# A change to a kernel

A Trainium2 kernel in Tile. Each change is traced through the code before it is run; then its result is given, and at the end why.

## The inputs

From the reference program:

~~~python
D_MODEL = 2048
BATCH = 1
SEQ = 256
DEPTH = 2
D_ATTN = D_MODEL
D_SSM = D_MODEL
D_MIX = D_ATTN + D_SSM
HEAD_DIM = 128
N_HEADS_ATTN = D_ATTN // HEAD_DIM
N_KV_GROUPS = 2
HEADS_PER_GROUP = N_HEADS_ATTN // N_KV_GROUPS
KV_WIDTH = N_KV_GROUPS * HEAD_DIM
CMP_BLOCK = 32
CMP_STRIDE = 16
CMP_RATIO = CMP_BLOCK // CMP_STRIDE
CMP_HIDDEN = 256
SLC_BLOCK = 64
N_SELECT = 16
WINDOW = 512
Q_BLOCK = 128
ROPE_THETA = 10000.0
NEG_INF = -1e30
SEL_FORCED = 1e4
SSM_HEAD_DIM = 64
N_HEADS_SSM = D_SSM // SSM_HEAD_DIM
N_SSM_GROUPS = 8
SSM_HEADS_PER_GROUP = N_HEADS_SSM // N_SSM_GROUPS
D_STATE = 128
CONV_WIDTH = 4
CONV_DIM = D_SSM + 2 * N_SSM_GROUPS * D_STATE
SSD_CHUNK = 256
PROJ_WIDTHS = (D_ATTN, KV_WIDTH, KV_WIDTH, KV_WIDTH, KV_WIDTH, KV_WIDTH, KV_WIDTH,
               3 * N_HEADS_ATTN, D_ATTN, CONV_DIM, N_HEADS_SSM, D_SSM)
D_PROJ = sum(PROJ_WIDTHS)
POS_OFFSET_MAX = 4096
kernel_name = "hymba_nsa_mamba2_hybrid"
_first_inputs = setup_inputs
~~~

The reference program's inputs, by name, type and shape:

~~~text
x: float32 [1, 256, 2048]
positions: int32 [1, 256]
norm_w: float32 [2, 2048]
w_in: float32 [2, 2048, 11856]
cmp_pe_k: float32 [2, 32, 128]
cmp_w1_k: float32 [2, 32, 128, 256]
cmp_w2_k: float32 [2, 256, 128]
cmp_pe_v: float32 [2, 32, 128]
cmp_w1_v: float32 [2, 32, 128, 256]
cmp_w2_v: float32 [2, 256, 128]
conv_w: float32 [2, 4, 4096]
conv_b: float32 [2, 4096]
dt_bias: float32 [2, 32]
a_log: float32 [2, 32]
d_skip: float32 [2, 32]
norm_attn_w: float32 [2, 2048]
norm_ssm_w: float32 [2, 2048]
w_out: float32 [2, 4096, 2048]
final_norm_w: float32 [2048]
~~~

## The kernel

This version passes the check below.

~~~python
from contextlib import ExitStack
import numpy as np
import concourse.bacc as bacc
import concourse.bass as bass
import concourse.tile as tile
from concourse import mybir
from concourse._compat import with_exitstack
from concourse.bass_utils import run_bass_kernel_spmd
F32 = mybir.dt.float32
F32R = mybir.dt.float32r
I32 = mybir.dt.int32
AF = mybir.ActivationFunctionType
OP = mybir.AluOpType
SEQ, DM, DEPTH = 256, 2048, 2
NK = DM // 128
EPS = 1e-6
NEG = -1e30
O_Q, O_KC, O_VC, O_KS, O_VS, O_KW, O_VW = 0, 2048, 2304, 2560, 2816, 3072, 3328
O_GATE, O_ZA, O_X, O_B, O_C, O_DT, O_ZS = 3584, 3632, 5680, 7728, 8752, 9776, 9808
P_NW, P_CW, P_CB, P_DS, P_NA, P_NS = 0, 16, 144, 176, 192, 208
P_PE, P_DTB, P_AL, P_FN, NP_ = 224, 288, 320, 352, 368
C_ID, C_MK, C_M2, C_CM, C_RV, C_I4, C_IF, C_SG, NC_ = 0, 128, 512, 768, 800, 801, 833, 834, 835
NF = 4
WARM = (1, 2, 1, 1, 1, 1, 1, 0)
WAITS = [1, 0, 0, 4, 0, 2, 0, 0, 0, 2, 0, 2, 0, 0, 0, 1, 1, 2, 0, 0, 0, 1, 1, 0, 3, 3, 2, 2, 0, 2, 1, 1, 2, 1, 0, 1, 1, 1, 1, 4, 3, 1, 1, 3, 4, 0, 1, 0, 0, 4, 4, 2, 2, 0, 1, 2, 0, 2, 2, 0, 1, 1, 1, 3]
EN = 3
ROPE, SINW = 37, 2
W1S, W1N, W1B = 8, 2, 4
def coltiles():
    t = [("gd", 0)]
    for g in range(8):
        t += [("C", g), ("B", g), ("x", 2 * g), ("x", 2 * g + 1), ("z", 2 * g), ("z", 2 * g + 1)]
    t += [("kc", 0), ("kc", 1), ("vc", 0), ("vc", 1)]
    t += [("q", 0), ("q", 1), ("ks", 0), ("kw", 0), ("ks", 1), ("kw", 1)]
    t += [("vs", 0), ("vw", 0), ("vs", 1), ("vw", 1)]
    for p in range(8):
        if p < 7:
            t += [("q", 2 * p + 2), ("q", 2 * p + 3)]
        t += [("za", 2 * p), ("za", 2 * p + 1)]
    return t
COL0 = {"C": O_C, "B": O_B, "x": O_X, "z": O_ZS, "kc": O_KC, "vc": O_VC, "ks": O_KS,
        "kw": O_KW, "vs": O_VS, "vw": O_VW, "q": O_Q, "za": O_ZA}
def items():
    out = []
    n = 0
    s = None
    tiles = coltiles()
    out += [("p",) + t + (hf,) for hf in range(2) for t in tiles[:NF]]
    for kind, i in tiles[NF:]:
        for hf in range(2):
            out.append(("p", kind, i, hf))
            if kind == "kc" and s is None:
                s = 0
            if s is not None:
                s += 1
                while n < 32 and s >= W1S and n < (s - W1S + W1N) // W1N * W1B:
                    out.append(("w", n // 16, n % 16))
                    n += 1
    tail = out[-4:]
    del out[-4:]
    for half in range(2):
        for d in range(NK):
            out += [("o", d, 2 - 2 * half, half), ("o", d, 3 - 2 * half, half)]
            if half == 0 and d == 1:
                out += tail
    return out
ITEMS = items()
WITEMS = [it for it in ITEMS if it[0] != "w"]
NS = len(WITEMS)
NW1 = 32
@with_exitstack
def body(ctx: ExitStack, tc: tile.TileContext, wst, w1, xin, pos, w2, par, con, y):
    nc = tc.nc
    ACT, DVE, PE, POOL = nc.scalar, nc.vector, nc.tensor, nc.gpsimd
    RS, RA = 5, 1
    FIRST = ((0, 256), (256, 512), (512, 1024))
    NR, NH, NL, LH, LL = 5, 4, 4, 2, 2
    pp = ctx.enter_context(tc.tile_pool(name="pp", bufs=1))
    qq = ctx.enter_context(tc.tile_pool(name="qq", bufs=1, space=bass.MemoryType.PSUM))
    dd = ctx.enter_context(tc.tile_pool(name="dd", bufs=1, space=bass.MemoryType.DRAM))
    ctx.enter_context(tc.manual_schedule())
    cnt = [0]
    def sb(shape, tag, dt=F32, bufs=1):
        cnt[0] += 1
        return pp.tile(shape, dt, tag=tag, name=f"{tag}_{cnt[0]}", bufs=bufs)
    def pst(tag, shape=(128, 512), bufs=1):
        cnt[0] += 1
        return qq.tile(list(shape), F32, tag=tag, name=f"p{tag}_{cnt[0]}", bufs=bufs)
    def W(k):
        for _ in range(WAITS[k]):
            yield
    table = [None]
    def act(out, in_, f=AF.Copy, **kw):
        if f in (AF.Ln, AF.Exp) and table[0] != AF.Exp:
            ACT.preload_act_table_set("natural_log_exp_and_others")
            table[0] = AF.Exp
        elif f in (AF.Silu, AF.Sin):
            table[0] = f
        ACT.activation(out, in_, f, **kw)
    def tt(out, a, b, op):
        DVE.tensor_tensor(out, a, b, op=op)
    def stt(out, a, s, b, op0, op1):
        DVE.scalar_tensor_tensor(out, a, s, b, op0=op0, op1=op1)
    def f(ap):
        return ap.bitcast(F32)
    def lo(out, full, hi):
        tt(out, full, f(hi), OP.subtract)
    def mm(out, lhsT, rhs, start, stop):
        PE.matmul(out, lhsT, rhs, start=start, stop=stop, skip_group_check=True)
    def mm3(out, ah, al, bh, bl, start, stop):
        mm(out, ah, bh, start, False)
        mm(out, ah, bl, False, False)
        mm(out, al, bh, False, stop)
    raw, hi_t, lo_t = {}, {}, {}
    state = {"dma": 0, "hi": 0, "lo": 0}
    def pump_dma():
        while state["dma"] < min(state["lo"] + NR, DEPTH * NS):
            d = state["dma"]
            raw[d] = sb([128, 1024], "wr", bufs=NR)
            nc.sync.dma_start(raw[d], wst[d])
            state["dma"] += 1
    def split(i, part=1024):
        while state["hi"] < min(i + LH + 1, DEPTH * NS):
            j = state["hi"]
            state["hi"] += 1
            hi_t[j] = sb([128, 1024], "wh", F32R, bufs=NH)
            for c in range(0, 1024, part):
                act(hi_t[j][:, c:c + part], raw[j][:, c:c + part])
        while state["lo"] < min(i + LL + 1, DEPTH * NS):
            j = state["lo"]
            state["lo"] += 1
            lo_t[j] = sb([128, 1024], "wl", F32R, bufs=NL)
            for c in range(0, 1024, part):
                lo(lo_t[j][:, c:c + part], raw[j][:, c:c + part], hi_t[j][:, c:c + part])
            pump_dma()
    xw = sb([128, NK + NK * SEQ], "xT")
    nw0 = xw[:, 0:NK]
    xT = xw[:, NK:].rearrange("p (a b) -> p a b", a=NK)
    cst = sb([128, NC_], "con")
    prm = sb([128, NP_], "par")
    attn = sb([128, NK, SEQ], "att")
    reg = attn.rearrange("p a b -> p (a b)")
    posi = sb([128, SEQ], "sin").bitcast(I32)
    def pump_one():
        d = state["dma"]
        raw[d] = sb([128, 1024], "wr", bufs=NR)
        nc.sync.dma_start(raw[d], wst[d])
        state["dma"] += 1
    def load_x(a, b):
        c = NK + SEQ * a if a else 0
        nc.sync.dma_start(xw[:, c:NK + SEQ * b], xin[:, c:NK + SEQ * b])
    raw[0] = sb([128, 1024], "wr", bufs=NR)
    state["dma"] = 1
    for a, b in FIRST:
        nc.scalar.dma_start(raw[0][:, a:b], wst[0][:, a:b])
    load_x(0, 1)
    load_x(1, 4)
    load_x(4, 8)
    pump_one()
    pump_one()
    load_x(8, 12)
    pump_one()
    load_x(12, 16)
    pump_one()
    nc.sync.dma_start(prm, par[0])
    nc.sync.dma_start(cst, con)
    pump_dma()
    ident = cst[:, C_ID:C_ID + 128]
    mk3 = cst[:, C_MK:C_MK + 384]
    ones = cst[:, C_MK + 128:C_MK + 256]
    tri = cst[:, C_MK:C_MK + 128]
    m2 = cst[:, C_M2:C_M2 + 256].rearrange("p (a b) -> p a b", a=2)
    cm = cst[:, C_CM:C_CM + 32].rearrange("p (a b) -> p a b", a=2)
    rv = cst[:, C_RV:C_RV + 1]
    i4 = cst[:, C_I4:C_I4 + 32]
    eps = sb([128, 1], "eps")
    DVE.memset(eps, EPS)
    ACT.preload_act_table_set("natural_log_exp_and_others")
    table[0] = AF.Exp
    sq = [None]
    cosT = sb([128, SEQ], "cos")
    sinT = [None]
    def rope_tables():
        for _ in range(ROPE):
            yield
        x, r = (sb([128, 512], "V", bufs=4) for _ in range(2))
        ang, n, r = x[:, 0:256], x[:, 256:512], r[:, 0:256]
        DVE.tensor_copy(ang, posi)
        sinT[0] = sn = sb([128, SEQ], "sin")
        yield
        DVE.tensor_scalar(ang, ang, cst[:, C_IF:C_IF + 1], None, op0=OP.mult)
        yield
        MG = 12582912.0
        DVE.tensor_scalar(n, ang, float(np.float32(1 / (2 * np.pi))), MG, op0=OP.mult, op1=OP.add)
        yield
        DVE.tensor_scalar(n, n, -MG, None, op0=OP.add)
        yield
        rest = 2 * np.pi
        parts = []
        for bits in (7, 12, 12, 24):
            e = np.floor(np.log2(abs(rest)))
            q = 2.0 ** (e - bits + 1)
            c = np.round(rest / q) * q if bits < 24 else float(np.float32(rest))
            parts.append(float(c))
            rest -= c
        src = ang
        for c in parts:
            stt(r, n, -c, src, OP.mult, OP.add)
            src = r
            yield
        PI = float(np.nextafter(np.float32(np.pi), np.float32(0)))
        DVE.tensor_scalar(r, r, PI, -PI, op0=OP.min, op1=OP.max)
        for _ in range(SINW):
            yield
        act(sn, r, AF.Sin)
        act(ang, r, AF.Sin, scale=0.5)
        yield
        tt(ang, ang, ang, OP.mult)
        yield
        DVE.tensor_scalar(cosT, ang, -2.0, 1.0, op0=OP.mult, op1=OP.add)
        yield
        DVE.tensor_scalar(sn, sn, cst[:, C_SG:C_SG + 1], None, op0=OP.mult)
    one = sb([128, 1], "one", F32R)
    onr = one.to_broadcast([128, 128])
    KT = [sb([128, 2, 2, 272], f"KT{g}", F32R) for g in range(2)]
    VC = [sb([96, 2, 128], f"VC{g}", F32R) for g in range(2)]
    PC = [None]
    for t in KT:
        POOL.memset(f(t[:, :, 0, 256:272]), 0.0)
    hd = sb([128, 2, 128], "hd")
    POOL.memset(hd, 0.0)
    hg = hd.rearrange("p b (g n) -> p b g n", g=2)
    cs = sb([128, 2, 32], "cs")
    dts = sb([128, 2, 32], "dts")
    gates = sb([128, 2, 48], "gates")
    def rms(srcs, n, v, y0, end=False, on=None, w=None):
        ps = pst("t", bufs=2)
        for j, a in enumerate(srcs):
            mm(ps[:, :256], ones if on is None else on, a, j == 0, j == len(srcs) - 1)
        yield from W(w[0]) if w else (None,)
        act(y0, ps[:, :256], AF.Ln, scale=1.0 / n, bias=eps)
        act(y0, y0, AF.Exp, scale=-0.5)
        if end:
            DVE.tensor_scalar(v, ps[:, :256], 1.0 / n, EPS, op0=OP.mult, op1=OP.add)
        else:
            act(v, ps[:, :256], AF.Identity, scale=1.0 / n, bias=eps)
        yield from W(w[1]) if w else (None,)
        stt(v, v, -0.5, y0, OP.mult, OP.mult)
        tt(v, v, y0, OP.mult)
        stt(v, v, 1.5, y0, OP.add, OP.mult)
    def sumsq(x_ap, first):
        if first:
            sq[0] = sb([128, 256], "SQ")
            act(sq[0], x_ap, AF.Square)
        else:
            t = sb([128, 256], "ev")
            act(t, x_ap, AF.Square)
            POOL.tensor_tensor(sq[0], sq[0], t, op=OP.add)
    sides = []
    pending = []
    def tick():
        for s in list(sides):
            try:
                next(s)
            except StopIteration:
                sides.remove(s)
    def after(fn):
        pending.append(fn)
    rr = [None]
    def rmul(dst):
        POOL.tensor_tensor(dst, dst, rr[0], op=OP.mult)
    def evac(ps, dst, mul=True):
        t = sb([128, 256], "ev")
        act(t, ps[:, 256:512])
        tt(dst, ps[:, :256], t, OP.add)
        if mul:
            rmul(dst)
    def scaled(src, wcol, dst):
        act(dst[:, :256], src, scale=wcol)
        stt(dst[:, 256:], src, wcol, f(dst[:, :256]), OP.mult, OP.subtract)
    def rope(u, c, s):
        n = u.shape[-1]
        t = sb([128, 256], "rt")
        t = t[:, :n] if len(u.shape) == 2 else t[:, :u.shape[1] * n].rearrange("p (a b) -> p a b", b=n)
        tt(t[0:64], u[64:128], s[64:128], OP.mult)
        tt(t[64:128], u[0:64], s[0:64], OP.mult)
        tt(u, u, c, OP.mult)
        tt(u, u, t, OP.add)
    wz = sb([128, 512], "za", F32R)
    DVE.memset(f(wz), 0.0)
    pz = pst("b2", (128, 1024))[:, 0:512]
    for _ in range(6):
        mm(pz, wz[:, 0:128], wz, True, True)
    h = [None] * NK
    def make_h(a, b):
        for k in range(a, b):
            h[k] = sb([128, 512], f"h{k}", F32R)
            scaled(xT[:, k], nw0[:, k:k + 1], h[k])
    state["hi"] = state["lo"] = 1
    hi_t[0] = sb([128, 1024], "wh", F32R, bufs=NH)
    lo_t[0] = sb([128, 1024], "wl", F32R, bufs=NL)
    for j, (a, b) in enumerate(FIRST):
        make_h((0, 1, 2)[j], (1, 2, 4)[j])
        act(hi_t[0][:, a:b], raw[0][:, a:b])
        lo(lo_t[0][:, a:b], raw[0][:, a:b], hi_t[0][:, a:b])
    make_h(4, 8)
    split(1 - LH)
    nc.gpsimd.dma_start(posi, bass.AP(tensor=pos.tensor, offset=pos.offset, ap=[[0, 128], [1, SEQ]]))
    xf = xT.rearrange("p a b -> p (a b)")
    def square(c):
        act(reg[:, c:c + 1024], xf[:, c:c + 1024], AF.Square)
    def first_slots(slot):
        if slot < 2:
            make_h(8 + 4 * slot, 12 + 4 * slot)
            square(1024 * slot)
        elif slot == 2:
            square(2048)
            tt(reg[:, 0:1024], reg[:, 0:1024], reg[:, 1024:2048], OP.add)
        elif slot == 3:
            square(3072)
            tt(reg[:, 0:1024], reg[:, 0:1024], reg[:, 2048:3072], OP.add)
        elif slot == 4:
            tt(reg[:, 0:1024], reg[:, 0:1024], reg[:, 3072:4096], OP.add)
            tt(reg[:, 0:512], reg[:, 0:512], reg[:, 512:1024], OP.add)
    sqs = [reg[:, 0:256], reg[:, 256:512]]
    for L in range(DEPTH):
        hn, sn = "hs"[L % 2], "sh"[L % 2]
        nxt = [None] * NK
        ms = [None] * NK
        V = [[None] * 2 for _ in range(2)]
        C = {}
        w1t = []
        def pump_w1(n):
            while len(w1t) < min(n, NW1):
                t = sb([128, 2, 256], "V", bufs=4)
                nc.sync.dma_start(t, w1[L * NW1 + len(w1t)])
                w1t.append(t)
        def gd_side(G):
            while not rr:
                yield
            rmul(G)
            if L == 0:
                act(one, ones[:, 0:1])
            yield from W(27)
            if L == 0:
                sides.append(rope_tables())
            yield from W(28)
            ps = pst("t", bufs=2).rearrange("p (a b) -> p a b", a=4)
            for b in range(2):
                PE.transpose(ps[:, b, :], G[:, b * 128:b * 128 + 128], ident)
            yield from W(29)
            x, e, z, q = (reg[:, 3584 + 64 * j:3648 + 64 * j].rearrange("p (a b) -> p a b", a=2) for j in range(4))
            ea = reg[:, 3840:3872]
            tt(x, ps[:, 0:2, 64:96], prm[:, None, P_DTB:P_DTB + 32].to_broadcast([128, 2, 32]), OP.add)
            act(gates, ps[:, 0:2, 0:48], AF.Exp, scale=-1.0)
            stt(e, x, -1.0, x, OP.mult, OP.max)
            yield from W(30)
            act(e, e, AF.Exp, scale=-1.0)
            act(ea, prm[:, P_AL:P_AL + 32], AF.Exp)
            yield from W(31)
            DVE.tensor_scalar(z, e, 2.0, None, op0=OP.add)
            DVE.reciprocal(z, z)
            tt(z, z, e, OP.mult)
            tt(e, z, z, OP.mult)
            DVE.tensor_scalar(q, e, 1.0 / 15, None, op0=OP.mult)
            yield from W(32)
            for k in (13, 11, 9, 7, 5, 3):
                stt(q, q, 1.0 / k, e, OP.add, OP.mult)
            yield from W(33)
            stt(q, q, 1.0, z, OP.add, OP.mult)
            DVE.tensor_scalar(q, q, 2.0, None, op0=OP.mult)
            stt(dts, x, 0.0, q, OP.max, OP.add)
            stt(z, dts, -1.0, ea[:, None, :].to_broadcast([128, 2, 32]), OP.mult, OP.mult)
            yield from W(34)
            yield from W(35)
            ps = pst("t", bufs=2)
            mm(ps[0:32, 0:256], z[:, 0, :], mk3[:, 0:256], True, False)
            mm(ps[0:32, 128:256], z[:, 1, :], tri, False, True)
            yield from W(36)
            cT = sb([128, 256], "rt")[0:32]
            act(cT, ps[0:32, :256])
            cum = C["cum"] = dd.tile([32, 256], F32, tag="cum", name=f"cum_{L}", bufs=2)
            nc.sync.dma_start(cum, cT)
            yield from W(37)
            ps = pst("t", bufs=2)
            for b in range(2):
                PE.transpose(ps[:, b * 32:b * 32 + 32], cT[:, b * 128:b * 128 + 128], ident[0:32, 0:32])
            yield from W(38)
            DVE.tensor_copy(cs, ps[:, 0:64].rearrange("p (a b) -> p a b", a=2))
            C["gd"] = 1
            yield from W(39)
            yield from W(40)
            DVE.tensor_scalar(gates, gates, 1.0, None, op0=OP.add)
            DVE.reciprocal(gates, gates)
            gv = gates.rearrange("p a (h b) -> p a h b", b=3)
            DVE.tensor_scalar(gv[:, 0, :, 0], gv[:, 0, :, 0], rv, None, op0=OP.mult)
        def conv_side(U, dst, ct):
            while not rr:
                yield
            rmul(U)
            yield from W(41)
            while C.get("conv") == slot:
                yield
            C["conv"] = slot
            w = prm[:, P_CW + 4 * ct:P_CW + 4 * ct + 4]
            act(dst, U, AF.Identity, scale=w[:, 3:4], bias=prm[:, P_CB + ct:P_CB + ct + 1])
            yield from W(42)
            for tap in (2, 1, 0):
                s = 3 - tap
                stt(dst[:, s:], U[:, :256 - s], w[:, tap:tap + 1], dst[:, s:], OP.mult, OP.add)
        def spread_side(g):
            while "cum" not in C:
                yield
            E = C["E", g] = sb([128, 1536], "B", bufs=2).rearrange("p (h l) -> p h l", h=4)
            cum = C["cum"]
            for to, a, b in ((0, 0, 256), (256, 128, 256)):
                src = bass.AP(tensor=cum.tensor, offset=cum.offset + 1024 * g + a,
                              ap=[[0, 128], [256, 4], [1, b - a]])
                nc.sync.dma_start(E[:, :, to:to + b - a], src)
        def ssm_side(g, CV):
            yield from W(0)
            act(CV, CV, AF.Silu)
            yield from W(1)
            while C.get("py", g - 1) < g - 1:
                yield
            bh = sb([128, 2, 256], "Q", F32R, bufs=2)
            act(bh, CV[:, 0:2])
            yield from W(2)
            bl = sb([128, 2, 256], "Q", F32R, bufs=2)
            POOL.tensor_tensor(bl, CV[:, 0:2], f(bh), op=OP.subtract)
            yield from W(3)
            cb = pst("b1")
            for c in (0, 128):
                mm3(cb[:, 2 * c:256 + c], bh[:, 1, c:c + 128], bl[:, 1, c:c + 128], bh[:, 0, c:], bl[:, 0, c:],
                    True, True)
            px = pst("t", bufs=2).rearrange("p (b c) -> p b c", b=2)
            for b in range(2):
                for c in range(2):
                    PE.transpose(px[:, b, c * 128:c * 128 + 128], CV[:, 2 + c, b * 128:b * 128 + 128], ident)
            yield from W(4)
            while "gd" not in C:
                yield
            E = C["E", g]
            cbm = reg[:, 1536:1920]
            tt(cbm, cb[:, :384], mk3, OP.mult)
            xdt = reg[:, 2048:2560].rearrange("p (b h c) -> p b h c", b=2, h=4)
            tt(xdt, px.rearrange("p b (h c) -> p b h c", h=4),
               dts[:, :, 4 * g:4 * g + 4, None].to_broadcast([128, 2, 4, 64]), OP.mult)
            yield from W(5)
            for hh in range(4):
                c = 4 * g + hh
                act(E[:, hh, 0:256], E[:, hh, 0:256], AF.Relu, scale=-1.0, bias=cs[:, 0, c:c + 1])
                act(E[:, hh, 256:384], E[:, hh, 256:384], AF.Relu, scale=-1.0, bias=cs[:, 1, c:c + 1])
                if hh < 3:
                    yield from W(6 + hh)
            yield from W(9)
            act(E, E, AF.Exp, scale=-1.0)
            yield from W(10)
            tt(E[:, 0:EN], E[:, 0:EN], cbm[:, None, :].to_broadcast([128, EN, 384]), OP.mult)
            for hh in range(EN, 4):
                POOL.tensor_tensor(E[:, hh], E[:, hh], cbm, op=OP.mult)
            yield from W(11)
            py = pst("o").rearrange("p (c l) -> p c l", c=2)
            for c in range(2):
                for j in range(2):
                    mm(py[64 * j:64 * j + 64, c], xdt[:, 0, 2 * c + j], E[:, 2 * c + j, 0:256], True, False)
                for j in range(2):
                    mm(py[64 * j:64 * j + 64, c, 128:256], xdt[:, 1, 2 * c + j], E[:, 2 * c + j, 256:384],
                       False, True)
            C["py"] = g
            yield from W(16)
            while C.get("a", g - 1) < g - 1:
                yield
            a = reg[:, 2560:3072].rearrange("p (c l) -> p c l", c=2)
            for c in range(2):
                stt(a[:, c], CV[:, 2 + c], prm[:, P_DS + 2 * g + c:P_DS + 2 * g + c + 1], py[:, c],
                    OP.mult, OP.add)
            tt(a, a, CV[:, 4:6], OP.mult)
            C["cv"] = g
            yield from W(17)
            s = reg[:, 3072:3584].rearrange("p (c l) -> p c l", c=2)
            act(s, a, AF.Square)
            yield from W(18)
            POOL.tensor_tensor(s[:, 0], s[:, 0], s[:, 1], op=OP.add)
            yield from W(19)
            for k in (2 * g, 2 * g + 1):
                ms[k] = sb([128, 512], f"{sn}{k}", F32R)
            sh, sl = ms[2 * g][:, 0:256], ms[2 * g][:, 256:512]
            act(sh, s[:, 0])
            yield from W(20)
            POOL.tensor_tensor(sl, s[:, 0], f(sh), op=OP.subtract)
            yield from W(21)
            m = reg[:, 3584:4096].rearrange("p (c l) -> p c l", c=2)
            r = s[:, 1]
            yield from rms([sh, sl], 256, r, m[:, 1], on=onr, w=(22, 23))
            yield from W(24)
            for c in range(2):
                k = 2 * g + c
                stt(m[:, c], a[:, c], prm[:, P_NS + k:P_NS + k + 1], r, OP.mult, OP.mult)
            yield from W(25)
            for c in range(2):
                k = 2 * g + c
                act(ms[k][:, :256], m[:, c])
            yield from W(26)
            for c in range(2):
                k = 2 * g + c
                lo(ms[k][:, 256:], m[:, c], ms[k][:, :256])
            C["a"] = g
        def build_U(u, g, kv):
            U = C["U", kv]
            pe = prm[:, P_PE + 32 * kv:P_PE + 32 * kv + 32]
            yield from W(43)
            DVE.tensor_copy(U[:, 16:32, g, 15], pe[:, 16:32])
            v = u.rearrange("p (c i) -> p i c", i=16)
            for r in range(2):
                n = 16 - r
                tt(U[:, r * 16:r * 16 + 16, g, 0:n], v[:, :, r:16],
                   pe[:, r * 16:r * 16 + 16, None].to_broadcast([128, 16, n]), OP.add)
        def cmp_side(kv, acc):
            s = sb([128, 256], "uu", bufs=3)
            act(s, acc[:, :256])
            yield from W(44)
            yield from W(45)
            ps = pst("t", bufs=2)
            for b in range(2):
                mm(ps[:, b * 32:b * 32 + 32], s[:, b * 128:b * 128 + 128], i4, True, True)
            yield from W(46)
            for c in (0, 48):
                act(hg[:, :, :, c:c + 16], ps[:, 0:64].rearrange("p (b g n) -> p b g n", b=2, g=2), AF.Silu)
            yield from W(47)
            yield from W(48)
            wc = C["w2"][:, 2 * kv:2 * kv + 2]
            ps = pst("t", bufs=2)
            if kv == 0:
                for b in range(2):
                    mm(ps[:, 0:32], wc[:, b], hg[:, b, :, 0:16], b == 0, b == 1)
                yield from W(49)
                u = C["U", 0][:, 0]
                act(u, ps[:, 0:32].rearrange("p (a b) -> p a b", a=2))
                bc = [t[:, None, 31::16].to_broadcast([128, 2, 15]) for t in (cosT, sinT[0])]
                rope(u[:, :, 0:15], bc[0], bc[1])
                yield from W(50)
                for g in range(2):
                    act(KT[g][:, 0, 0, 256:271], u[:, g, 0:15])
                    lo(KT[g][:, 1, 0, 256:271], u[:, g, 0:15], KT[g][:, 0, 0, 256:271])
                C["kcmp"] = 1
            else:
                for g in range(2):
                    for b in range(2):
                        mm(ps[0:64, 128 * g:128 * g + 128], hg[:, b, g], wc[:, b], b == 0, b == 1)
                yield from W(51)
                for g in range(2):
                    for t in range(2):
                        for r in (0, 32):
                            act(VC[g][r:r + 32, t], ps[32 * t:32 * t + 32, 128 * g:128 * g + 128])
                yield from W(52)
                for g in range(2):
                    for t in range(2):
                        lo(VC[g][64:96, t], ps[32 * t:32 * t + 32, 128 * g:128 * g + 128], VC[g][0:32, t])
                C["vcmp"] = 1
        def k_side(u, g, b):
            yield from W(53)
            rope(u, cosT, sinT[0])
            yield from W(54)
            u = u.rearrange("p (a b) -> p a b", a=2)
            c = slice(128 * b, 128 * b + 128)
            act(KT[g][:, 0, :, c], u)
            yield from W(55)
            lo(KT[g][:, 1, :, c], u, KT[g][:, 0, :, c])
            C["nk"] = C.get("nk", 0) + 1
        def v_side(u, g, b):
            yield from W(56)
            yield from W(57)
            V[g][b] = sb([128, 2, 2, 128], "V", F32R, bufs=4)
            ps = pst("t", bufs=2)
            for t in range(2):
                PE.transpose(ps[:, t * 128:t * 128 + 128], u[:, t * 128:t * 128 + 128], ident)
            yield from W(58)
            p3 = ps[:, 0:256].rearrange("p (a b) -> p a b", a=2)
            act(V[g][b][:, :, 0], p3)
            yield from W(59)
            lo(V[g][b][:, :, 1], p3, V[g][b][:, :, 0])
            C["nv"] = C.get("nv", 0) + 1
        def q_side(u, i):
            yield from W(60)
            while C["py"] < 7:
                yield
            Q = C["Q", i] = sb([128, 2, 256], "Q", F32R, bufs=2)
            rope(u, cosT, sinT[0])
            yield from W(61)
            act(Q[:, 0], u)
            yield from W(62)
            lo(Q[:, 1], u, Q[:, 0])
            if i % 2:
                sides.append(att_side(i // 2, (C["Q", i - 1], Q)))
        SC = -float(128 ** -0.5)
        def att_side(p, Q):
            g = p // 4
            kt = KT[g]
            while "w1v" not in C:
                yield
            A = sb([128, 1600], "A")
            S = A[:, 64:1600].rearrange("p (h c) -> p h c", h=2)
            Sc = A[:, 0:64].rearrange("p (h t n) -> p h t n", h=2, t=2)
            nm = sb([128, 2, 2, 3], "nm", bufs=2)
            sm = sb([128, 2, 2, 3], "sm", bufs=2)
            def scores(hh):
                s0 = pst("b1")
                for i, (a, b) in enumerate(((0, 0), (0, 1), (1, 0))):
                    mm(s0[:, :272], Q[hh][:, a, 0:128], kt[:, b, 0, :], i == 0, i == 2)
                s1 = pst("b2", (128, 1024))
                for i, (a, b) in enumerate(((0, 0), (0, 1), (1, 0))):
                    mm(s1[:, 0:272], Q[hh][:, a, 128:256], kt[:, b, 0, :], i == 0, i == 2)
                    mm(s1[:, 512:768], Q[hh][:, a, 128:256], kt[:, b, 1, 0:256], i == 0, i == 2)
                return s0, s1.rearrange("p (a b) -> p a b", a=2)
            def views(hh):
                s = S[:, hh]
                return [s[:, 0:128], s[:, 128:256], Sc[:, hh, 0],
                        s[:, 256:512].rearrange("p (a b) -> p a b", a=2),
                        s[:, 512:768].rearrange("p (a b) -> p a b", a=2), Sc[:, hh, 1]]
            def ttr(o, i, m, acc):
                DVE.tensor_tensor_reduce(out=o, in0=i, in1=m, op0=OP.add, op1=OP.min, scale=SC,
                                         scalar=3e38, accum_out=acc)
            def masked(hh, s0, s1):
                v = views(hh)
                ins = [(s0[:, 0:128], m2[:, 1]), (s0[:, 128:256], m2[:, 1]), (s0[:, 256:272], cm[:, 0]),
                       (s1[:, :, 0:128], m2), (s1[:, :, 128:256], m2), (s1[:, 0, 256:272], cm[:, 1])]
                for j, (i, m) in enumerate(ins):
                    ttr(v[j], i, m, nm[:, hh, j // 3, j % 3:j % 3 + 1])
            def expo(hh):
                v = views(hh)
                for j in range(6):
                    act(v[j], v[j], AF.Exp, scale=-1.0, bias=nm[:, hh, j // 3, j % 3:j % 3 + 1],
                        accum_out=sm[:, hh, j // 3, j % 3:j % 3 + 1])
            while "kcmp" not in C or C["nk"] < 4:
                yield
            s = scores(0)
            yield
            masked(0, *s)
            yield
            s = scores(1)
            expo(0)
            yield
            masked(1, *s)
            yield
            expo(1)
            yield
            DVE.reciprocal(sm, sm)
            gp = gates.rearrange("p a (h b) -> p h a b", b=3)[:, 2 * p:2 * p + 2]
            perm = (1, 2, 0)
            for j in range(3):
                tt(sm[:, :, :, j], sm[:, :, :, j], gp[:, :, :, perm[j]], OP.mult)
            w = S[:, :, 0:256].rearrange("p h (k c) -> p h k c", k=2)
            tt(w, w, sm[:, :, 0, 0:2, None].to_broadcast([128, 2, 2, 128]), OP.mult)
            for hh in range(2):
                for k in range(2):
                    w = S[:, hh, 256 + 256 * k:512 + 256 * k]
                    act(w, w, scale=sm[:, hh, 1, k:k + 1])
            tt(Sc, Sc, sm[:, :, :, 2:3].to_broadcast([128, 2, 2, 16]), OP.mult)
            yield
            while C.get("nv", 0) < 4 or "vcmp" not in C:
                yield
            PH = sb([128, 1536], "B", F32R, bufs=2)
            PL = sb([128, 1536], "B", F32R, bufs=2)
            pts = []
            for k in range(2):
                pt = pst("t", bufs=2)
                for hh in range(2):
                    PE.transpose(pt[:, hh * 256:hh * 256 + 128], S[:, hh, 128 * k:128 * k + 128], ident)
                    PE.transpose(pt[:, hh * 256 + 128:hh * 256 + 256],
                                 S[:, hh, 256 + 256 * k:384 + 256 * k], ident)
                pts.append(pt)
            yield
            for k in range(2):
                act(PH[:, 512 * k:512 * k + 512], pts[k])
            yield
            for k in range(2):
                c = slice(512 * k, 512 * k + 512)
                lo(PL[:, c], pts[k], PH[:, c])
            yield
            pt = pst("t", bufs=2)
            for k in range(2):
                for hh in range(2):
                    PE.transpose(pt[:, k * 256 + hh * 128:k * 256 + hh * 128 + 128],
                                 S[:, hh, 384 + 256 * k:512 + 256 * k], ident)
            pk = pst("t", bufs=2)
            PE.transpose(pk[0:64, 0:128], A[:, 0:64], ident)
            yield
            c = slice(1024, 1536)
            act(PH[:, c], pt)
            pcc = PC[0]
            for hh in range(2):
                for r in (0, 64):
                    act(pcc[r:r + 32, 128 * hh:128 * hh + 128], pk[32 * hh:32 * hh + 32, 0:128])
            yield
            lo(PL[:, c], pt, PH[:, c])
            for hh in range(2):
                q = slice(128 * hh, 128 * hh + 128)
                lo(pcc[32:64, q], pk[32 * hh:32 * hh + 32, 0:128], pcc[0:32, q])
            yield
            o = pst("o")
            for k in range(2):
                vv = V[g][k]
                c = slice(512 * k, 512 * k + 512)
                mm3(o, vv[:, 0, 0], vv[:, 0, 1], PH[:, c], PL[:, c], k == 0, False)
            o2 = o.rearrange("p (h q) -> p h q", h=2)
            for t in range(2):
                mm(o2[:, :, 128 * t:128 * t + 128], VC[g][:, t], pcc.rearrange("p (h q) -> p h q", h=2), False, False)
            o2 = o2[:, :, 128:256]
            for k in range(2):
                vv = V[g][k]
                c = slice(1024 + 256 * k, 1280 + 256 * k)
                hv = PH[:, c].rearrange("p (h q) -> p h q", h=2)
                lv = PL[:, c].rearrange("p (h q) -> p h q", h=2)
                mm3(o2, vv[:, 1, 0], vv[:, 1, 1], hv, lv, False, k == 1)
            yield
            a = reg[:, 512 * p:512 * p + 512]
            while ("zs", p) not in C:
                yield
            za = C["za", p]
            tt(a, o, za, OP.mult)
            POOL.tensor_tensor(za, a, a, op=OP.mult)
            if p == 0:
                sq[0] = sb([128, 256], "SQ")
                POOL.tensor_tensor(sq[0], za[:, 0:256], za[:, 256:512], op=OP.add)
            else:
                for j in range(2):
                    POOL.tensor_tensor(sq[0], sq[0], za[:, 256 * j:256 * j + 256], op=OP.add)
            if p == 7:
                yield
                r = sb([128, 256], "uu", bufs=3)
                yield from rms([sq[0]], DM, r, sb([128, 256], "uu", bufs=3))
                yield
                for k in range(NK + 2):
                    if k < NK:
                        stt(attn[:, k], attn[:, k], prm[:, P_NA + k:P_NA + k + 1], r, OP.mult, OP.mult)
                    if 0 < k <= NK:
                        ma[k - 1] = sb([128, 512], f"{hn}{k - 1}", F32R)
                        act(ma[k - 1][:, :256], attn[:, k - 1])
                    if k > 1:
                        lo(ma[k - 2][:, 256:], attn[:, k - 2], ma[k - 2][:, :256])
                    yield
                if L + 1 < DEPTH:
                    C["prm"] = sb([128, NP_], "par")
                    nc.gpsimd.dma_start(C["prm"], par[L + 1])
        ma = [None] * NK
        def on_coltile(kind, i, ps):
            if kind == "gd":
                G = sb([128, 512], "za")[:, 0:256]
                evac(ps, G, False)
                sides.append(gd_side(G))
            elif kind in ("C", "B", "x"):
                g = i // 2 if kind == "x" else i
                if kind == "x":
                    assert C.get("cv", -1) >= g - 2
                if kind == "C":
                    if g % 2:
                        t = reg[:, 0:1536]
                    else:
                        if g == 0:
                            C["A"] = sb([128, 1600], "A")
                        t = C["A"][:, 0:1536]
                    C["CV"] = t.rearrange("p (a b) -> p a b", a=6)
                U = sb([128, 256], "uu", bufs=3)
                evac(ps, U, False)
                ct = {"C": 24 + i, "B": 16 + i, "x": i}[kind]
                s = {"C": 0, "B": 1, "x": 2 + i % 2}[kind]
                sides.append(conv_side(U, C["CV"][:, s], ct))
            elif kind == "z":
                evac(ps, C["CV"][:, 4 + i % 2])
                if i % 2:
                    sides.append(ssm_side(i // 2, C["CV"]))
                else:
                    sides.append(spread_side(i // 2))
            elif kind in ("kc", "vc"):
                if i == 0 and kind == "kc":
                    C["w2"] = sb([128, 4, 128], "za")
                    nc.gpsimd.dma_start(C["w2"], w2[L])
                    pump_w1(4)
                    for j, X in ((1, sb([128, 1600], "A")), (0, sb([128, 1536], "B", bufs=2))):
                        C["U", j] = X[:, 0:1024].rearrange("p (r g n) -> p r g n", r=32, g=2)
                u = sb([128, 256], "uu", bufs=3)
                evac(ps, u)
                sides.append(build_U(u, i, int(kind == "vc")))
            elif kind in ("ks", "kw", "vs", "vw"):
                u = sb([128, 256], "uu", bufs=3)
                evac(ps, u)
                sides.append((k_side if kind[0] == "k" else v_side)(u, i, int(kind[1] == "w")))
            elif kind == "q":
                if i == 0:
                    PC[0] = sb([96, 256], "PC", F32R)
                u = sb([128, 256], "uu", bufs=3)
                evac(ps, u)
                sides.append(q_side(u, i))
            elif kind == "za":
                if i % 2 == 0:
                    C["za", i // 2] = sb([128, 512], "za")
                z = C["za", i // 2]
                evac(ps, z[:, 256 * (i % 2):256 * (i % 2) + 256])
                if i % 2:
                    def zs(z=z, p=i // 2):
                        yield from W(63)
                        act(z, z, AF.Silu)
                        C["zs", p] = 1
                    sides.append(zs())
        slot = -1
        acc_of = {}
        for it in ITEMS:
            if it[0] == "w":
                kv, j = it[1], it[2]
                if j == 0:
                    C["acc"] = pst("b2", (128, 1024)) if kv == 0 else pst("o")
                acc = C["acc"]
                U = C["U", kv].rearrange("p r g n -> p r (g n)")
                rw = w1t[16 * kv + j]
                for m in range(2):
                    q = 2 * (j % 2) + m
                    mm(acc[32 * q:32 * q + 32, 0:256], U[:, 2 * j + m], rw[:, m], j < 2, j > 13)
                pump_w1(16 * kv + j + 5)
                if j == 15:
                    sides.append(cmp_side(kv, acc))
                    if kv:
                        C["w1v"] = 1
                continue
            slot += 1
            i = L * NS + slot
            if it[0] == "p":
                first, last = it[3] == 0, it[3] == 1
                src = h[8 * it[3]:8 * it[3] + 8]
            else:
                d, kq = it[1:3]
                first, last = kq % 2 == 0, kq % 2 == 1
                src = ms[8 * kq - 16:8 * kq - 8] if kq >= 2 else ma[8 * kq:8 * kq + 8]
            if first:
                acc_of[it[1:3] if it[0] == "p" else d] = (
                    pst("o") if slot == 1 else pst("b1") if slot == 3 else pst("pj", bufs=2))
            ps = acc_of[it[1:3] if it[0] == "p" else d]
            wh = hi_t[i].rearrange("p (k c) -> p k c", k=8)
            wl = lo_t[i].rearrange("p (k c) -> p k c", k=8)
            final = i == DEPTH * NS - 1
            n = 8 if final else 2 if it[0] == "p" and (L or slot) else 1
            for a in range(0, 8, n):
                for k in range(a, a + n):
                    mm(ps, wh[:, k], src[k], first and k == 0, False)
                for k in range(a, a + n):
                    mm(ps[:, 0:256], wl[:, k], src[k][:, 0:256], False, last and k == 7)
                if L == 0 and slot == 0:
                    for _ in range(WARM[a]):
                        mm(pz, wz[:, 0:128], wz, True, True)
            if slot == 3:
                for fn in pending:
                    fn()
                pending[:] = []
            split(i)
            if slot == 0:
                rr[:] = []
                rt_ = sb([128, 256], "rr")
                rgen = rms(sqs, DM, rt_, sb([128, 256], "uu", bufs=3))
            if L == 0:
                first_slots(slot)
            if slot == (0 if L else RS):
                next(rgen)
            if slot == (1 if L else RS + RA):
                next(rgen)
            if slot == (1 if L else RS + RA + 1):
                for _ in rgen:
                    pass
                rr.append(rt_)
            todo, pending[:] = list(pending), []
            for fn in todo:
                fn()
            tick()
            if last:
                if it[0] == "p":
                    after(lambda kind=it[1], j=it[2], ps=ps: on_coltile(kind, j, ps))
                else:
                    def fin(d=it[1], half=it[3], ps=ps):
                        tt(xT[:, d], xT[:, d], ps[:, 256:512], OP.add)
                        tt(xT[:, d], xT[:, d], ps[:, 0:256], OP.add)
                        if not half:
                            return
                        if d < NK - 1:
                            sumsq(xT[:, d], d == 0)
                        else:
                            t = sb([128, 256], "ev")
                            act(t, xT[:, d], AF.Square)
                            C["sqs"] = [sq[0], t]
                        if L + 1 < DEPTH:
                            nxt[d] = sb([128, 512], f"{sn}{d}", F32R)
                            scaled(xT[:, d], C["prm"][:, P_NW + d:P_NW + d + 1], nxt[d])
                        else:
                            act(xT[:, d], xT[:, d], scale=prm[:, P_FN + d:P_FN + d + 1])
                    after(fin)
        for fn in pending:
            fn()
        pending[:] = []
        while sides:
            tick()
        h, sqs = nxt, C["sqs"]
        if L + 1 < DEPTH:
            prm = C["prm"]
    r = sb([128, 256], "rr")
    for _ in rms(sqs, DM, r, sb([128, 256], "uu", bufs=3), True):
        pass
    for c, n in ((0, 1), (1, 1), (2, 2), (4, 2), (6, 2), (8, 2), (10, 2), (12, 2), (14, 2)):
        eng = POOL if c in (4, 10) else DVE
        x2 = xT[:, c:c + n]
        eng.tensor_tensor(x2, x2, r[:, None, :].to_broadcast([128, n, 256]), op=OP.mult)
        nc.sync.dma_start(y[:, c:c + n], x2)
def constants():
    c = np.zeros((128, NC_), np.float32)
    i = np.arange(128)
    tri = (i[:, None] <= i[None, :]).astype(np.float32)
    c[:, C_ID:C_ID + 128] = np.eye(128)
    c[:, C_MK:C_MK + 128] = tri
    c[:, C_MK + 128:C_MK + 256] = 1.0
    c[:, C_MK + 256:C_MK + 384] = tri
    c[:, C_M2 + 128:C_M2 + 256] = np.where(i[None, :] <= i[:, None], 0.0, NEG)
    for b in range(2):
        t = i + 128 * b
        n = np.arange(16)
        ok = (16 * n[None, :] + 31 <= t[:, None]) & (n[None, :] < 15)
        c[:, C_CM + 16 * b:C_CM + 16 * b + 16] = np.where(ok, 0.0, NEG)
    c[:, C_RV] = i >= 31
    for r in range(128):
        c[r, C_I4 + r % 32] = 1.0
    c[:, C_IF] = np.tile((10000.0 ** (-np.arange(64, dtype=np.float64) / 64)).astype(np.float32), 2)
    c[:, C_SG] = np.where(i < 64, 1.0, -1.0)
    return c
def pack_weights(w_in, w_out):
    out = np.empty((DEPTH * NS, 128, 1024), np.float32)
    for l in range(DEPTH):
        wi = w_in[l].reshape(2, 8, 128, -1)
        wo = w_out[l].reshape(4, 8, 128, -1)
        for n, it in enumerate(WITEMS):
            d3 = out[l * NS + n].reshape(128, 8, 128)
            if it[0] == "p":
                kind, i, hf = it[1:]
                if kind == "gd":
                    d3[:] = 0.0
                    d3[:, :, 0:48] = wi[hf][:, :, O_GATE:O_GATE + 48].transpose(1, 0, 2)
                    d3[:, :, 64:96] = wi[hf][:, :, O_DT:O_DT + 32].transpose(1, 0, 2)
                else:
                    c = COL0[kind] + 128 * i
                    d3[:] = wi[hf][:, :, c:c + 128].transpose(1, 0, 2)
            else:
                d, kq = it[1], it[2]
                d3[:] = wo[kq][:, :, 128 * d:128 * d + 128].transpose(1, 0, 2)
    return out
def pack_w1(w1k, w1v):
    w = np.stack([w1k, w1v], 1).reshape(DEPTH * NW1, 2, 128, 256)
    return np.ascontiguousarray(w.transpose(0, 2, 1, 3))
def cols(v):
    return v.reshape(-1, 128).T
def pack_params(norm_w, pe_k, pe_v, conv_w, conv_b, dt_bias, a_log, d_skip,
                norm_attn_w, norm_ssm_w, final_norm_w):
    p = np.zeros((DEPTH, 128, NP_), np.float32)
    for l in range(DEPTH):
        q = p[l]
        q[:, P_NW:P_NW + 16] = cols(norm_w[l])
        q[:, P_CW:P_CW + 128] = conv_w[l].reshape(4, 32, 128).transpose(2, 1, 0).reshape(128, 128)
        q[:, P_CB:P_CB + 32] = cols(conv_b[l])
        q[:, P_DS:P_DS + 16] = cols(np.repeat(d_skip[l], 64))
        q[:, P_NA:P_NA + 16] = cols(norm_attn_w[l])
        q[:, P_NS:P_NS + 16] = cols(norm_ssm_w[l])
        q[:, P_PE:P_PE + 32] = pe_k[l].T
        q[:, P_PE + 32:P_PE + 64] = pe_v[l].T
        q[:, P_DTB:P_DTB + 32] = dt_bias[l][None, :]
        q[:, P_AL:P_AL + 32] = a_log[l][None, :]
        q[:, P_FN:P_FN + 16] = cols(final_norm_w)
    return p
def layout(x, positions, norm_w, w_in, cmp_pe_k, cmp_w1_k, cmp_w2_k, cmp_pe_v, cmp_w1_v, cmp_w2_v,
           conv_w, conv_b, dt_bias, a_log, d_skip, norm_attn_w, norm_ssm_w, w_out, final_norm_w):
    A = lambda v: np.asarray(v)
    return [
        pack_weights(A(w_in), A(w_out)),
        pack_w1(A(cmp_w1_k), A(cmp_w1_v)),
        np.ascontiguousarray(np.concatenate([
            cols(A(norm_w)[0]), A(x)[0].T.reshape(NK, 128, SEQ).transpose(1, 0, 2).reshape(128, NK * SEQ)], 1)),
        np.ascontiguousarray(A(positions)[0]),
        np.ascontiguousarray(np.stack([A(cmp_w2_k), A(cmp_w2_v)], 1).reshape(DEPTH, 4, 128, 128).transpose(0, 2, 1, 3)),
        pack_params(A(norm_w), A(cmp_pe_k), A(cmp_pe_v), A(conv_w), A(conv_b),
                    A(dt_bias), A(a_log), A(d_skip), A(norm_attn_w), A(norm_ssm_w), A(final_norm_w)),
        constants(),
    ]
_NAMES = ("wst", "w1", "xin", "pos", "w2", "par", "con")
def kernel(**inputs):
    arrays = layout(**inputs)
    nc = bacc.Bacc("TRN2", target_bir_lowering=False, num_devices=1)
    aps = [nc.dram_tensor(n, a.shape, mybir.dt.from_np(a.dtype), kind="ExternalInput").ap()
           for n, a in zip(_NAMES, arrays)]
    y = nc.dram_tensor("y", (128, NK, SEQ), F32, kind="ExternalOutput").ap()
    with tile.TileContext(nc) as tc:
        body(tc, *aps, y)
    if not nc.is_finalized():
        nc.finalize()
    r = run_bass_kernel_spmd(nc, [dict(zip(_NAMES, arrays))], core_ids=[0])
    out = np.asarray(r.results[0]["y"])
    return np.ascontiguousarray(out.transpose(2, 1, 0).reshape(1, SEQ, DM))
~~~

## The check

Each version is built for the chip and then run in the instruction-level simulator with its race detector on. The run must end, and the outputs must be finite and agree with the reference within bounds. A version can fail by a data race, a semaphore race, a deadlock, NaN or inf, wrong values, a read of memory that it has not written, or a refusal by the build. The simulator fills memory that was never written with NaN and refuses most reads of bytes that still belong to an earlier tile. Tile gives a tile its slot at its first write; tiles of one tag take their slots in the order in which the code first writes them, while other ready work may be reordered; a deadlock over slots is found when the kernel is built. The race detector takes semaphore waits and drains, with what follows from them, as order. Queue order serves between TensorE's matmuls and transposes, except in the row-tile case below; on another engine it does not order a compute instruction's write after an earlier compute instruction's read, whatever the distance. It also counts as data races, when nothing orders them, two engines on one PSUM bank and 32-partition quadrant, reads included; two matmuls from different row tiles of one tiling mode into one bank and quadrant; and two Pool instructions in which different Q7 cores both read or both write the same 16 partitions, the cores being counted from each operand's start partition. A wait on an engine's compute instruction covers its earlier compute instructions. Most reads of SBUF or PSUM bytes last written under another tensor's name are refused, padding included.

## Change 1, to the kernel above

~~~diff
--- before.py
+++ after.py
@@ -21,7 +21,7 @@
 P_PE, P_DTB, P_AL, P_FN, NP_ = 224, 288, 320, 352, 368
 C_ID, C_MK, C_M2, C_CM, C_RV, C_I4, C_IF, C_SG, NC_ = 0, 128, 512, 768, 800, 801, 833, 834, 835
 NF = 4
-WARM = (1, 2, 1, 1, 1, 1, 1, 0)
+WARM = (2, 1, 0, 1, 2, 1, 0, 0)
 WAITS = [1, 0, 0, 4, 0, 2, 0, 0, 0, 2, 0, 2, 0, 0, 0, 1, 1, 2, 0, 0, 0, 1, 1, 0, 3, 3, 2, 2, 0, 2, 1, 1, 2, 1, 0, 1, 1, 1, 1, 4, 3, 1, 1, 3, 4, 0, 1, 0, 0, 4, 4, 2, 2, 0, 1, 2, 0, 2, 2, 0, 1, 1, 1, 3]
 EN = 3
 ROPE, SINW = 37, 2
@@ -72,8 +72,8 @@
 def body(ctx: ExitStack, tc: tile.TileContext, wst, w1, xin, pos, w2, par, con, y):
     nc = tc.nc
     ACT, DVE, PE, POOL = nc.scalar, nc.vector, nc.tensor, nc.gpsimd
-    RS, RA = 5, 1
-    FIRST = ((0, 256), (256, 512), (512, 1024))
+    RS, RA = 6, 0
+    FIRST = ((0, 256, 0, 1), (256, 512, 1, 3), (512, 1024, 3, 5))
     NR, NH, NL, LH, LL = 5, 4, 4, 2, 2
     pp = ctx.enter_context(tc.tile_pool(name="pp", bufs=1))
     qq = ctx.enter_context(tc.tile_pool(name="qq", bufs=1, space=bass.MemoryType.PSUM))
@@ -151,11 +151,15 @@
         nc.sync.dma_start(xw[:, c:NK + SEQ * b], xin[:, c:NK + SEQ * b])
     raw[0] = sb([128, 1024], "wr", bufs=NR)
     state["dma"] = 1
-    for a, b in FIRST:
-        nc.scalar.dma_start(raw[0][:, a:b], wst[0][:, a:b])
+    def load_w(a, b, eng):
+        eng.dma_start(raw[0][:, a:b], wst[0][:, a:b])
     load_x(0, 1)
-    load_x(1, 4)
-    load_x(4, 8)
+    load_w(0, 256, nc.scalar)
+    load_x(1, 3)
+    load_w(256, 512, nc.sync)
+    load_x(3, 5)
+    load_w(512, 1024, nc.sync)
+    load_x(5, 8)
     pump_one()
     pump_one()
     load_x(8, 12)
@@ -289,7 +293,7 @@
     wz = sb([128, 512], "za", F32R)
     DVE.memset(f(wz), 0.0)
     pz = pst("b2", (128, 1024))[:, 0:512]
-    for _ in range(6):
+    for _ in range(7):
         mm(pz, wz[:, 0:128], wz, True, True)
     h = [None] * NK
     def make_h(a, b):
@@ -299,27 +303,28 @@
     state["hi"] = state["lo"] = 1
     hi_t[0] = sb([128, 1024], "wh", F32R, bufs=NH)
     lo_t[0] = sb([128, 1024], "wl", F32R, bufs=NL)
-    for j, (a, b) in enumerate(FIRST):
-        make_h((0, 1, 2)[j], (1, 2, 4)[j])
+    for a, b, k0, k1 in FIRST:
+        make_h(k0, k1)
         act(hi_t[0][:, a:b], raw[0][:, a:b])
         lo(lo_t[0][:, a:b], raw[0][:, a:b], hi_t[0][:, a:b])
-    make_h(4, 8)
-    split(1 - LH)
-    nc.gpsimd.dma_start(posi, bass.AP(tensor=pos.tensor, offset=pos.offset, ap=[[0, 128], [1, SEQ]]))
+    make_h(5, 8)
+    split(1 - LH, 512)
     xf = xT.rearrange("p a b -> p (a b)")
     def square(c):
         act(reg[:, c:c + 1024], xf[:, c:c + 1024], AF.Square)
     def first_slots(slot):
-        if slot < 2:
-            make_h(8 + 4 * slot, 12 + 4 * slot)
-            square(1024 * slot)
-        elif slot == 2:
+        if slot in (1, 2):
+            make_h(4 + 4 * slot, 8 + 4 * slot)
+        elif slot == 3:
+            nc.gpsimd.dma_start(posi, bass.AP(tensor=pos.tensor, offset=pos.offset, ap=[[0, 128], [1, SEQ]]))
+            square(0)
+            square(1024)
+        elif slot == 4:
+            tt(reg[:, 0:1024], reg[:, 0:1024], reg[:, 1024:2048], OP.add)
             square(2048)
-            tt(reg[:, 0:1024], reg[:, 0:1024], reg[:, 1024:2048], OP.add)
-        elif slot == 3:
             square(3072)
+        elif slot == 5:
             tt(reg[:, 0:1024], reg[:, 0:1024], reg[:, 2048:3072], OP.add)
-        elif slot == 4:
             tt(reg[:, 0:1024], reg[:, 0:1024], reg[:, 3072:4096], OP.add)
             tt(reg[:, 0:512], reg[:, 0:512], reg[:, 512:1024], OP.add)
     sqs = [reg[:, 0:256], reg[:, 256:512]]
~~~

### Trace

1. Hunks, in order.
- `WARM` gets new counts; warm-up matmuls into `pz` (tag `b2`) between the slot-0 matmuls.
- `RS, RA` goes 5,1 to 6,0: the slots at which `rgen` advances. `FIRST` becomes 4-tuples.
- Loads: `raw[0]` (tag `wr`) is now filled by one ACT-queue DMA and two SP-queue DMAs; `xw` is loaded as blocks 0-1, 1-3, 3-5, 5-8.
- Seven initial warm matmuls instead of six.
- The `make_h` ranges follow `FIRST`; `split(1 - LH, 512)`; the `posi` DMA (tag `sin`) moves into slot 3.
- `first_slots` is rescheduled: `h8`..`h15`, the squares in `reg` (tag `att`) and their sums.

2. Load coverage. `load_x(a, b)` starts at column 0 for a = 0, otherwise at 16 + 256a, and ends at 16 + 256b. The pieces are 0:272, 272:784, 784:1296, 1296:2064, and then the unchanged 2064:3088 and 3088:4112. These tile all 4112 columns with no overlap, and `nw0` is inside the first. `raw[0]` receives 0:256, 256:512 and 512:1024, all 1024 columns. Does any old two-value unpacking of `FIRST` survive? The load loop is gone and the other loop reads `for a, b, k0, k1 in FIRST`. Closed.

3. Slots of `wr`. `raw[0]` is first written by `load_w(0, 256, nc.scalar)`, before the `pump_one` that writes `raw[1]`. The four `pump_one` calls give d = 1..4, so `state["dma"]` is 5, and `pump_dma()` with lo = 0 has limit 5 and does nothing. The writes to `raw[0]` come from two queues, whose order is not fixed, but the column ranges are disjoint and Tile makes each reader wait for the DMA of its own range. The issuing SP queue has nothing before these loads that waits on compute.

4. Head of the compute. Trip 1: `make_h(0, 1)`, split of 0:256. Trip 2: `make_h(1, 3)`, 256:512. Trip 3: `make_h(3, 5)`, 512:1024. Then `make_h(5, 8)`. So `h0`..`h7` are each made once, before slot 0 takes `h[0:8]`. `raw[0][:, 0:256]` is the matrix block for k = 0, 1; this piece covers the matching weights, and PE waits for each operand in turn.

5. `split(-1, 512)`. The hi limit is -1+2+1 = 2, with hi = 1, so j = 1 only. Columns 0:512 and 512:1024 go through `act`, then the same two through `lo`. `part` was already a parameter, and 1024/512 is two full trips. Afterwards lo = 2, so `pump_dma` reaches 7: `raw[5]` replaces `raw[0]` and `raw[6]` replaces `raw[1]`. All readers of both are already emitted: the `FIRST` loop for `raw[0]`, this call for `raw[1]`. An SP wait on ACT and DVE work that itself needs only earlier loads forms no cycle.

6. Are `h8`..`h15` ready in Python and in time? The first eight items are `("p", t, hf)` with hf = 0 at slots 0-3 and hf = 1 at slots 4-7. `src = h[8:16]` is first sliced at slot 4. `first_slots(1)` runs `make_h(8, 12)` and `first_slots(2)` runs `make_h(12, 16)`, so no `None` is sliced. Slot 0 now does nothing there: `slot in (1, 2)` is false and no other branch matches.

7. Squares. Slot 3 writes `reg` 0:1024 and 1024:2048. Slot 4 adds 1024:2048 into 0:1024, then squares to 2048:3072 and 3072:4096. Slot 5 adds 2048:3072 and 3072:4096, then folds 512:1024 into 0:512. Every term is written before it is read, and the four blocks are each added once. The remaining `sqs` are 0:256 and 256:512, whose sum equals the sum over all 16 blocks. `xf` is not altered until `fin`, far later. The ACT-to-DVE pairs on `reg` are dependencies of one tile, which Tile tracks.

8. Does `rms` now read `sqs` too soon? At slot 5 `first_slots` runs, and the old `RS` of 5 would have consumed right after it; now slot 6 does `next(rgen)`, emitting the two `mm` on tag `t`, and the same slot does the second `next`, because `slot == RS + RA` is also 6. With `w` None each `yield from` gives one yield, so the second call emits the Ln, Exp and Identity. Slot 7 (`RS + RA + 1`) exhausts it and appends `rr`. The old values were 5, 6, 7, so the `uu` and `rr` tiles are first written at slot 6 as before, ahead of the C tile's `U` in that slot, and `rr` appears at slot 7 as before. PE-to-ACT is a semaphore Tile adds.

9. Does anything claim `reg` or tag `t` before that? `gd_side` is started at slot 5 but holds on `while not rr`, so its `reg[:, 3584:...]` writes and its `t` tile come at slot 7 or later, after the slot-5 reads. `CV` for g = 1 uses `reg[:, 0:1536]` only from a much later item. No new overlap.

10. `posi`. The first read is `DVE.tensor_copy(ang, posi)` in `rope_tables`, appended by `gd_side` after `rr` exists, then `ROPE` = 37 yields. The DMA at slot 3 is emitted well before. The second `sin` tile `sn` is written after that copy, so slot order is `posi`, then `sn`. `first_slots` runs only for L = 0, so the DMA issues once. It takes no transpose, so the Pool queue may carry it.

11. Warm-ups. `n` is 1 at slot 0 of layer 0, so a runs 0..7 and `WARM[7]` exists. Each writes `pz` with start and stop, in its own `b2` tile away from slot 0's `pj`; the Trainium skill says MATMULs complete in program order, and these all use the full array, not different row tiles. `wz` is memset beforehand. `G` reuses `za` at slot 5, after the last warm-up is emitted at slot 0.

12. Weighing. No fault was met. The riskiest new access is the `sqs` read in `rms` after the squares were delayed by up to two slots; it is closed by `elif slot == 5:` finishing the fold before `if slot == (0 if L else RS)` fires at 6. Second is the delayed `h8`..`h15`, closed by slot 2 preceding slot 4. The forecast is that the version passes.

Verdict before the run: it passes the check (chance of passing: 95 in 100).

### Result

The version passed the check. It also gave the right result on a Trainium2 chip.

## Why change 1 passed

A near version deadlocked:

~~~text
DeadlockException: Deadlock detected!
Tile uu_97_480 (needed by I-483, InstTensorTensor from kernel.py::101) is waiting for a slot of tag 'uu' of pool 'pp' (bufs=3); all of that tag's slots are held by uu_77_366, uu_82_395, uu_88_425.
Tile wr_102_512 (needed by I-513, InstDMACopy from kernel.py::120) is waiting for a slot of tag 'wr' of pool 'pp' (bufs=5); all of that tag's slots are held by wr_74_360, wr_81_390, wr_87_420, wr_92_454, wr_96_478.
Tile ppj_103_518 (needed by I-519, InstMatmult from kernel.py::109) is waiting for a slot of tag 'pj' of pool 'qq' (bufs=2); all of that tag's slots are held by ppj_84_399, ppj_93_457.
[cut]
~~~

From that version to this one:

~~~diff
--- before.py
+++ after.py
@@ -73,5 +73,5 @@
     nc = tc.nc
     ACT, DVE, PE, POOL = nc.scalar, nc.vector, nc.tensor, nc.gpsimd
-    RS, RA = 6, 1
+    RS, RA = 6, 0
     FIRST = ((0, 256, 0, 1), (256, 512, 1, 3), (512, 1024, 3, 5))
     NR, NH, NL, LH, LL = 5, 4, 4, 2, 2
~~~

The tightest place is tag `uu` (`bufs=3`), and `RS, RA = 6, 0` keeps it right. The two `next(rgen)` calls fall in slot 6 and `rr.append(rt_)` in slot 7; with 5, 1 the calls fell in slots 5 and 6 and the append likewise in slot 7.

Counted from the code: the `U` of C, B, x0 and x1 are written in slots 6, 7, 8 and 10. `conv_side` holds its `U` until `rr`, multiplies, then yields once (`WAITS[41]` is 1) and once more (`WAITS[42]` is 1). With `rr` at slot 7, C multiplies in 7, starts its convolution in 8 and emits its last taps in 9, so x1's `U` in slot 10 finds a slot.

With `RS, RA = 6, 1`, `rr` comes at slot 8 and C's taps in slot 10's `tick()`, which runs after `fn()` has issued x1's evacuation. Three tiles are then held. The message says so: `uu_97_480` waits while `uu_77_366`, `uu_82_395` and `uu_88_425` hold the tag, likely x1 against C, B and x0. The `wr` and `pj` waits likely follow from it.

The rule is from the message: a first write waits while all of its tag's slots are held. Under `manual_schedule()`, the release emitted behind that write likely cannot overtake it. The later squares are safe because slot 5 ends the fold before slot 6 reads `sqs`.

The trace in hindsight. Step 8 decided it: it shows `rr` still appearing at slot 7 and the `rms` tiles first written at slot 6. It did not follow the `uu` slots on to x1's `U` in slot 10, where one slot's delay deadlocks.

Step 12 is false in "the squares were delayed by up to two slots": `square(0)` moved from slot 0 to slot 3, three slots; the others moved two, two and one. The fold still ends at slot 5.

The pass settles the build's slot order and, for the version run, the moved `posi` load and the later `h8` to `h15`; the right result on the chip is reported separately.

To carry over. When a change shifts the slot at which a shared scale such as `rr` becomes ready, count the tiles of the waiting tag (`uu`, three slots) until the first holder's last read, and check that this read is emitted before the fourth tile's first write.
